# A change to a kernel

A Trainium2 kernel in raw Bass. Each change is traced through the code before it is run; then its result is given, and at the end why.

## The inputs

From the reference program:

~~~python
D_MODEL = 2048
BATCH = 1
SEQ = 256
DEPTH = 2
CHUNK = 64
Q_BLOCK = 128
HEAD_DIM = 128
N_HEADS = D_MODEL // HEAD_DIM
H_SB = N_HEADS // 3
H_FOX = N_HEADS // 3
H_DIFF = N_HEADS - H_SB - H_FOX
MIX_WIDTH = N_HEADS * HEAD_DIM
DIFF_HALF = HEAD_DIM // 2
N_IN = 3 * MIX_WIDTH + H_FOX
N_EXPERTS = 16
N_GROUPS = 4
EXPERTS_PER_GROUP = N_EXPERTS // N_GROUPS
TOP_K = 2
D_EXPERT = D_MODEL // 4
EPS = 1e-6
kernel_name = 'hybrid_diff_sb_fox_groupmoe_trunk'
_drawn_inputs = setup_inputs
def setup_inputs(seed: int = 0) -> dict:
    key = jax.random.key(seed)
    ks = jax.random.split(key, 24)
    f32 = jnp.float32
    nrm = lambda k, shape, sc: jax.random.normal(k, shape, f32) * sc
    gain = lambda k, shape: 1.0 + 0.02 * jax.random.normal(k, shape, f32)
    res_scale = (2.0 * DEPTH) ** -0.5
    return {
        'x': jax.random.normal(ks[0], (BATCH, SEQ, D_MODEL), f32),
        'attn_norm': gain(ks[1], (DEPTH, D_MODEL)),
        'w_in': nrm(ks[2], (DEPTH, D_MODEL, N_IN), D_MODEL ** -0.5),
        'b_forget': jax.random.uniform(ks[3], (DEPTH, H_FOX), f32, 1.0, 6.0),
        'qnorm_diff': gain(ks[4], (DEPTH, DIFF_HALF)),
        'knorm_diff': gain(ks[5], (DEPTH, DIFF_HALF)),
        'lam_q1': nrm(ks[6], (DEPTH, DIFF_HALF), 0.1),
        'lam_k1': nrm(ks[7], (DEPTH, DIFF_HALF), 0.1),
        'lam_q2': nrm(ks[8], (DEPTH, DIFF_HALF), 0.1),
        'lam_k2': nrm(ks[9], (DEPTH, DIFF_HALF), 0.1),
        'subln_diff': gain(ks[10], (DEPTH, HEAD_DIM)),
        'onorm_sb': gain(ks[11], (DEPTH, HEAD_DIM)),
        'qnorm_fox': gain(ks[12], (DEPTH, HEAD_DIM)),
        'knorm_fox': gain(ks[13], (DEPTH, HEAD_DIM)),
        'onorm_fox': gain(ks[14], (DEPTH, HEAD_DIM)),
        'w_out': nrm(ks[15], (DEPTH, MIX_WIDTH, D_MODEL), MIX_WIDTH ** -0.5 * res_scale),
        'ffn_norm': gain(ks[16], (DEPTH, D_MODEL)),
        'w_router': nrm(ks[17], (D_MODEL, N_EXPERTS), D_MODEL ** -0.5),
        'router_bias': nrm(ks[18], (N_EXPERTS,), 0.01),
        'w_gate': nrm(ks[19], (DEPTH, N_EXPERTS, D_MODEL, D_EXPERT), D_MODEL ** -0.5),
        'w_up': nrm(ks[20], (DEPTH, N_EXPERTS, D_MODEL, D_EXPERT), D_MODEL ** -0.5),
        'w_down': nrm(ks[21], (DEPTH, N_EXPERTS, D_EXPERT, D_MODEL), D_EXPERT ** -0.5 * res_scale),
    }
def setup_inputs(seed=0):
    import zlib
    import numpy as np
    out = dict(_drawn_inputs(seed))
    spreads = {}
    factors = {}
    for name, (base, spread) in spreads.items():
        noise = np.random.default_rng([zlib.crc32(name.encode()), seed]).standard_normal(out[name].shape)
        drawn = base * np.exp(spread * noise) if base else spread * noise
        out[name] = jnp.asarray(drawn.astype(out[name].dtype))
    for name, factor in factors.items():
        out[name] = (out[name] * factor).astype(out[name].dtype)
    return out
~~~

## The kernel

This version passes the check below. Parts that the changes do not touch are left out, as marked.

~~~python
from contextlib import ExitStack, contextmanager
import numpy as np
import concourse.bass as bass
from concourse import mybir
F32 = mybir.dt.float32
F32R = mybir.dt.float32r
I32 = mybir.dt.int32
U32 = mybir.dt.uint32
ALU = mybir.AluOpType
ACT = mybir.ActivationFunctionType
AX = mybir.AxisListType.X
P = 128
D, SEQ, DEPTH = 2048, 256, 2
NT = SEQ // P
NC = D // P
HD = 128
# ... lines 17 to 20 left out
FPAD = HC + 1
NE, NG, F = 16, 4, D // 4
EG = NE // NG
EPS = 1e-6
SLOTS = P // 2
STACK = 2 * SLOTS
BIG = 1e30
NOWHERE = 1048576.0
COLS = 512
UNIT = 4 * COLS
HALF = UNIT // 2
PART = 2 * D * F // (P * UNIT)
# ... lines 33 to 36 left out
RAW = 4
DEEP = 8
CUT = 4
DEEP_CUT = 6
# ... lines 41 to 51 left out
Q_AT = [3 * HD * i if i < LATE else 3 * HD * LATE + 2 * HD * (i - LATE) for i in range(NH)]
K_AT = [q + HD for q in Q_AT]
V_AT = [3 * HD * i + 2 * HD if i < LATE else 3 * HD * LATE + HD * (2 * (NH - LATE) + i - LATE) for i in range(NH)]
SPAN = P + SEQ
# ... lines 56 to 79 left out
def steps_at(after, late=None):
    at = {}
# ... lines 82 to 98 left out
for _g in range(NH // 2):
    PAIR.setdefault(max(n for n, h in OUT.items() if 2 * min(_g, 6) in h or 2 * _g + 1 in h) + 1, []).append(_g)
PAIR[max(PAIR)] = [6, 7]
# ... lines 102 to 125 stand in the diff
    t = np.zeros((P, CONST), np.float32)
    i, j = np.arange(P)[:, None], np.arange(P)[None, :]
# ... lines 128 to 135 left out
    q = np.concatenate([np.broadcast_to(i, (P, P)), np.broadcast_to(i + P, (P, SEQ))], 1)
    k = np.concatenate([np.arange(P), np.arange(SEQ)])[None, :]
# ... lines 138 to 163 left out
class Tally:
# ... lines 165 to 174 left out
    def due(self, k, n=1):
        e = self.e
        self.n[k] = self.n.get(k, 0) + n
        if k in self.reg:
            if k not in self.base:
                self.base[k] = e.snap(self.reg[k])
            value = self.base[k] + self.n[k]
        else:
            a, b = FIXED[k]
            value = self.start.get(k, 0) + self.n[k] + self.layer * a
            if b:
                if "rounds" not in self.base:
                    self.base["rounds"] = e.snap(self.rounds)
                value = value + self.base["rounds"] * b
        return value
# ... lines 190 to 193 left out
    def ahead(self, k, n):
        value = self.due(k, n)
        self.n[k] -= n
        return value
# ... lines 198 to 244 left out
def trunk(nc, x_in, in_units, forget_w, out_units, expert_units, norms, small_in, const_in, router_in,
          rows_dram, picks_dram, out):
    with ExitStack() as ctx:
# ... lines 248 to 251 left out
        bank = [ctx.enter_context(nc.psum_tensor(f"bank{i}", [P, COLS], F32)) for i in range(8)]
        x = sb("x", [P, NT, D])
        xh = sb("xh", [P, NC, SEQ], F32R)
# ... lines 255 to 265 left out
        actT = sb("actT", [P, F // P, 3 * SLOTS], F32R)
# ... lines 267 to 285 left out
        def table(at, width, form=None, **sizes):
# ... lines 287 to 300 left out
        ident, after, upto = cst("ident"), cst("after"), cst("upto")
        before, ones = cst("before"), cst("ones")
# ... lines 303 to 307 left out
        ring = [raw[:, j, :] for j in range(RAW)] + [spare[:, j * UNIT:(j + 1) * UNIT] for j in range(DEEP - RAW)]
        gathered = [spare[0:SLOTS, (4 + b) * D:(5 + b) * D] for b in range(2)]
        picked = [spare[:, 4 * D:5 * D], spare[:, 5 * D:6 * D], rows[:, 1, :], wide[:, :]]
        last_rows = rows[SLOTS:STACK, 0, :]
        back = [table(192, P), table(852, P)]
        spare_cut = xl[:, :, :].rearrange("p (k c) n -> p k (c n)", k=4)
        high = [wh[:, j, :] for j in range(CUT)] + [spare_cut[:, j, :] for j in range(2)]
        low = [wl[:, j, :] for j in range(CUT)] + [spare_cut[:, 2 + j, :] for j in range(2)]
# ... lines 316 to 321 stand in the diff
        turned_qk_bank, score_bank, middle_bank = bank[4], (bank[5], bank[6]), bank[7]
        out_bank = [middle_bank] * LATE + [bank[m] for m in (4, 6, 4, 6, 4, 6, 5, 7)]
        turned_w = wT[:, :, :].rearrange("p a n -> p (a n)")
        wide_act = turned_w[:, 0:F]
        gate_act = turned_w[:, F:F + 4 * SLOTS]
        act = turned_qk[:, 592:592 + 4 * SLOTS]
        S = {n: sem(n) for n in (
            "start_landed const_landed x_landed out_stored router_ready hi_ready lo_ready cut_free block_out "
            "xt_banked xt_hi xt_lo gate_out gate_turned up_out up_turned sigmoid act_ready act_hi act_lo "
            "out_ready out_free proj_free "
            "act_done dve_done fence").split() + [k for k in FIXED if k not in ("cut_free", "block_out", "raw_landed5", "raw_landed7")]}
# ... lines 333 to 343 left out
        def _(e):
# ... lines 345 to 370 left out
            for j in range(4):
                e.wait_ge(S["x_cols"], t_.due("x_cols") + 4 * DEPTH)
# ... lines 373 to 377 left out
        def _(e):
            t_ = tally(e, start={"out_ready": 1},
                       counted=("xt_banked", "out_ready", "scattered0", "scattered1"))
            for layer in t_.layers():
# ... lines 382 to 387 left out
                for k in range(2):
                    e.dma_start(picks_dram[k * SEQ:(k + 1) * SEQ, :], x_in).then_inc(S["picks_filled"], 16)
# ... lines 390 to 405 left out
                def scatter(k):
                    e.wait_ge(S["out_ready"], t_.due("out_ready"))
# ... lines 408 to 417 left out
                with t_.one_round():
# ... lines 419 to 445 left out
                    e.wait_ge(S["out_ready"], t_.due("out_ready", NE - LAST))
        @block.scalar
        def _(e):
            act_ = nc.scalar.activation
            t_ = tally(e, start={"block_out": 2}, counted=(
                "cut_free", "block_out", *(f"raw_landed{j}" for j in range(DEEP)),
                "xt_banked", "gate_turned", "act_ready", "out_free", "act_done"))
            normed = [i for j in sorted(NORMED) for i in NORMED[j]]
            def cut(h, slots=RAW, first=0):
                j = (first + h // 2) % slots
                if h % 2 == 0:
                    e.wait_ge(S[f"raw_landed{j}"], t_.due(f"raw_landed{j}", 16))
# ... lines 458 to 469 stand in the diff
                    ins = act_(rows[:, t, cols], x[:, t, cols], ACT.Square, accum_out=stat[:, 0, t, at:at + 1])
                return ins
            def turned_hi(g, gain, m):
                e.wait_ge(S["t_banked"], t_.due("t_banked"))
                for c in (2 * g, 2 * g + 1):
                    last = act_(xh[:, c, :], bank[m][:, c % 2 * SEQ:(c % 2 + 1) * SEQ], ACT.Copy,
# ... lines 476 to 482 left out
            act_(rt[:, :, 0:NE], router_raw, ACT.Copy).then_inc(S["router_ready"], 1)
            e.wait_ge(S["router_ready"], 2)
            e.wait_ge(S["x_landed"], 16 * NT)
            for layer in t_.layers():
# ... lines 487 to 495 left out
                def stick_scores(i):
# ... lines 497 to 500 left out
                    act_(score[:, b, 1, :], score_bank[0][:, 0:SPAN], ACT.Abs).then_inc(S["act_done"], 1)
                    act_(score[:, b, 0, :], score_bank[0][:, 0:SPAN], ACT.Copy).then_inc(S["z_ready"], 1)
# ... lines 503 to 518 left out
                def turned(i):
                    if KIND[i] == "b":
                        e.wait_ge(S["sum_ready"], t_.due("sum_ready"))
                        act_(score[:, i % 2, 1, :], score[:, i % 2, 1, :], ACT.Exp).then_inc(S["a_ready"], 1)
# ... lines 523 to 526 left out
                    act_(weights[i], middle_bank[:, 0:SPAN], ACT.Copy).then_inc(S["wT_ready"], 1)
# ... lines 528 to 538 left out
                def head_squares(j):
                    e.wait_ge(S["block_out"], t_.by("block_out", j + 1))
                    for i in NORMED[j]:
                        if i != normed[0]:
                            e.wait_ge(S["sq_ready"], t_.by("sq_ready", normed.index(i)))
                        parts = 4 if KIND[i] == "a" else 2
                        for t in range(NT):
                            for k in range(parts):
                                at, n = Q_AT[i] + k * (2 * HD // parts), 2 * HD // parts
                                to = t * 2 * HD + k * n
# ... lines 549 to 551 left out
                def during(n):
                    if n in (5, 6):
                        if n == 5:
                            e.wait_ge(S["x_ready"], t_.due("x_ready", NT))
                        ins = square_rows(slice(0, D), 0, (n - 5,))
                        if n == 6:
                            ins.then_inc(S["rows_squared"], 1)
                    if n == 7:
                        e.wait_ge(S["lam_dots"], t_.due("lam_dots"))
                        act_(lam[:, 0:2], lam[:, 0:2], ACT.Exp).then_inc(S["lam_exp"], 1)
                    if n == 17:
                        e.wait_ge(S["f_ready"], t_.due("f_ready"))
                        act_(logf[:, 1, :, :], logf[:, 1, :, :], ACT.Exp).then_inc(S["act_done"], 1)
                        e.wait_ge(S["act_done"], t_.due("act_done"))
                        act_(logf[:, 1, :, :], logf[:, 1, :, :], ACT.Ln, bias=1.0).then_inc(S["f_log"], 1)
# ... lines 567 to 570 left out
                    if n == 20:
                        e.wait_ge(S["d_turned"], t_.due("d_turned"))
                        act_(ndcT[:, :], bank[6][0:HC, 0:SEQ], ACT.Copy, scale=-1.0).then_inc(S["dT_ready"], 1)
# ... lines 574 to 592 left out
                    if n == HALVES - 4:
                        e.wait_ge(S["block_out"], t_.by("block_out", NBLOCKS - 1))
                        square_rows(slice(0, D - COLS), 1)
                for g in range(NC // 2):
                    turned_hi(g, layer_gain(0), 4 + g % 4)
                    cut(g)
                    if g == 3:
                        e.wait_ge(S["small_landed"], t_.due("small_landed", 32))
                        act_(fc[:, :, 0:FPAD], fcr[:, :, :], ACT.Copy).then_inc(S["f_hi"], 1)
# ... lines 602 to 607 left out
                square_rows(slice(D - COLS, D), 0).then_inc(S["rows_squared"], 1)
                for g in range(6, 8):
                    turned_hi(g, layer_gain(1), 4 + g % 4)
                e.wait_ge(S["r_summed"], t_.due("r_summed"))
                act_(route[:, 0, :, :], route[:, 0, :, :], ACT.Exp, scale=-1.0).then_inc(S["r_exp"], 1)
                def rows_hi(b, g, m=7):
# ... lines 614 to 619 stand in the diff
                    e.wait_ge(S["gate_turned"], t_.due("gate_turned"))
# ... lines 621 to 630 stand in the diff
                        e.wait_ge(S["out_free"], t_.due("out_free"))
                    ins = act_(expert_out[b][:, k * COLS:(k + 1) * COLS], bank[2 + k][0:SLOTS, :], ACT.Copy,
                               scale=slots[0:SLOTS, bass.ds(n, 1), 2:3].rearrange("p a b -> p (a b)"))
                    if k == 3:
                        ins.then_inc(S["out_ready"], 1)
# ... lines 636 to 684 stand in the diff
        def _(e):
            mm = nc.tensor.matmul
            t_ = tally(e, start={"lo_ready": 2 * DEEP},
                       counted=("lo_ready", "block_out", "xt_lo", "gate_out", "up_out", "act_lo", "out_ready",
                                "gather_landed0", "gather_landed1"))
            def three(out, at, tok, rh, rl, start, stop):
                mm(out, xh[:, at, tok], rh, start=start, stop=False)
                mm(out, xh[:, at, tok], rl, start=False, stop=False)
                return mm(out, xl[:, at, tok], rh, start=False, stop=stop)
# ... lines 694 to 714 left out
            def half(n):
# ... lines 716 to 725 left out
                last.then_inc(S["cut_free"], 1)
# ... lines 727 to 780 left out
            def output(i):
                at, w = V_AT[i], weights[i]
                if i in (LATE, LATE + 4):
                    e.wait_ge(S["block_out"], t_.ahead("block_out", 1))
# ... lines 785 to 797 left out
            def turn_gathered(b, g, m=7):
                if g == 0:
                    e.wait_ge(S[f"gather_landed{b}"], t_.due(f"gather_landed{b}", 16))
                if m == 7:
                    e.wait_ge(S["xt_lo"], t_.due("xt_lo"))
                t_.fence()
                for c in range(8):
                    at = (8 * g + c) * P
                    last = e.transpose(bank[m][:, c * SLOTS:(c + 1) * SLOTS], gathered[b][:, at:at + P],
                                       ident[0:SLOTS, 0:SLOTS])
                last.then_inc(S["xt_banked"], 1)
            def turn_act(at, out, turned):
                e.wait_ge(S[out], t_.due(out))
                for k in range(F // P):
                    last = mm(bank[6][:, at + k * SLOTS:at + (k + 1) * SLOTS], wide_act[:, k * P:(k + 1) * P],
                              cst("fold"), start=True, stop=True)
                last.then_inc(S[turned], 1)
            def up_half(b, m, h, j):
                e.wait_ge(S["lo_ready"], t_.due("lo_ready"))
                for c in range(2):
                    k = slice(c * COLS, (c + 1) * COLS)
                    mm(bank[m][:, :], stacked[b][:, 2 * h + c, :], high[j][:, k], start=(h + c == 0),
                       stop=False)
# ... lines 821 to 838 stand in the diff
                    e.wait_ge(S["chosen_ready"], t_.due("chosen_ready"))
                for k in experts:
                    for t in range(NT):
                        last = mm(bank[4][0:SLOTS, 4 * k:4 * k + 4], chosen[:, t, k, :], info[:, t, k, :],
                                  start=(t == 0), stop=(t == NT - 1))
                if experts[-1] == NE - 1:
                    pair = [chosen[:, t, LAST:NE, :].rearrange("p n s -> p (n s)") for t in range(NT)]
                    for t in range(NT):
                        mm(bank[4][:, 4 * NE:4 * NE + 4], pair[t], info[:, t, NE - 1, :], start=(t == 0),
# ... lines 848 to 850 left out
                if experts[-1] in (FIRST - 1, NE - 1):
                    last.then_inc(S["slot_banked"], 1)
# ... lines 853 to 880 stand in the diff
            e.wait_ge(S["router_ready"], 2)
            for layer in t_.layers():
                def forget(n):
# ... lines 884 to 890 left out
                    if n == 18:
                        e.wait_ge(S["logf_ready"], t_.due("logf_ready"))
                        for t in range(NT):
                            for u in range(t + 1):
                                last = mm(bank[6][:, t * HC:(t + 1) * HC], upto if u == t else ones,
# ... lines 896 to 904 left out
                def next_rows(h):
                    if h >= 4:
                        at_least("t_lo", NC + h - 3)
                    if h == 4:
                        e.wait_ge(S["block_out"], t_.ahead("block_out", 1))
# ... lines 910 to 913 left out
                for g in range(NC // 2):
                    if g % 2 == 0:
                        e.wait_ge(S["x_cols"], t_.due("x_cols"))
# ... lines 917 to 921 left out
                for n in range(4, HALVES):
# ... lines 923 to 936 left out
                    for g in MIXED.get(n, ()):
                        at_least("mix_scaled", g + 1)
                        if g in (0, 4):
                            e.wait_ge(S["block_out"], t_.ahead("block_out", 1))
# ... lines 941 to 953 left out
                for t in range(NT):
                    for u in range(t + 1):
                        mm(bank[5][:, t * NE:(t + 1) * NE], before if u == t else ones, route[:, 7, u, :],
                           start=(u == 0), stop=(u == t))
                for t in range(NT):
                    last = mm(bank[5][:, NT * NE:(NT + 1) * NE], ones, route[:, 7, t, :],
                              start=(t == 0), stop=(t == NT - 1))
                last.then_inc(S["rank_banked"], 1)
                with t_.one_round():
                    e.sem_inc(S["cut_free"], DEEP_CUT - CUT)
                    e.wait_ge(S["out_ready"], t_.ahead("out_ready", 1))
                    list_slots(range(FIRST))
                    for g in range(2):
# ... lines 967 to 981 stand in the diff
            v = nc.vector
            t_ = tally(e, start={"cut_free": CUT, "block_out": 2}, tells=False,
                       counted=("hi_ready", "xt_hi", "sigmoid", "act_hi", "up_turned", "dve_done"))
            def cut(h, slots=RAW, first=0):
                e.wait_ge(S["hi_ready"], t_.due("hi_ready"))
# ... lines 987 to 994 stand in the diff
            def inverse_root(st, a, b, scale, to=None):
                ms, y, r = st[:, 0, :, a:b], st[:, 1, :, a:b], st[:, 2, :, a:b]
                for k, (c, d) in scale.items():
# ... lines 998 to 1006 left out
                for k in range(3):
# ... lines 1008 to 1012 left out
                    done = r if to is None else to
# ... lines 1014 to 1044 left out
            e.sem_inc(S["x_cols"], 4)
            e.sem_inc(S["again_read"], 4)
            e.sem_inc(S["out_ready"], 1)
# ... lines 1048 to 1053 left out
            for layer in t_.layers():
                e.sem_inc(S["x_cols"], 4)
# ... lines 1056 to 1061 left out
                def scales():
# ... lines 1063 to 1067 left out
                    for k in range(2):
                        ins = v.tensor_tensor_reduce(out=scratch, in0=vec[:, 2 * k, :], in1=vec[:, 2 * k + 1, :],
                                                     scale=1.0, scalar=0.0, op0=ALU.mult, op1=ALU.add,
                                                     accum_out=lam[:, k:k + 1])
                        if k == 0:
                            ins.then_inc(S["dve_done"], 1)
                            e.wait_ge(S["dve_done"], t_.due("dve_done"))
                    ins.then_inc(S["lam_dots"], 1)
                def lam_all():
                    e.wait_ge(S["lam_exp"], t_.due("lam_exp"))
                    v.tensor_tensor(lam[:, 2:3], lam[:, 0:1], lam[:, 1:2], ALU.subtract).then_inc(S["dve_done"], 1)
# ... lines 1079 to 1091 left out
                def head_norms(j):
# ... lines 1093 to 1101 left out
                    for i in heads:
                        n = NORM_AT[i + 1] - NORM_AT[i]
                        for t in range(NT):
                            ins = scaled_heads(proj[:, t, Q_AT[i]:Q_AT[i] + 2 * HD],
                                               stat[:, 2, t, NORM_AT[i]:NORM_AT[i + 1]], n)
                    ins.then_inc(S["qk_ready"], 1)
                def forget():
                    e.wait_ge(S["f_banked"], t_.due("f_banked"))
                    e.wait_ge(S["const_landed"], 16)
                    for t in range(NT):
                        ins = v.scalar_tensor_tensor(out=logf[:, 0, t, :], in0=bank[4 + t][:, 0:HC],
                                                     scalar=rx[:, t:t + 1], in1=sml("bf"),
                                                     op0=ALU.mult, op1=ALU.add)
                    ins.then_inc(S["dve_done"], 1)
                    e.wait_ge(S["dve_done"], t_.due("dve_done"))
                    for t in range(NT):
                        ins = v.scalar_tensor_tensor(out=logf[:, 0, t, :], in0=bank[4 + t][:, FPAD:FPAD + HC],
                                                     scalar=rx[:, t:t + 1], in1=logf[:, 0, t, :],
                                                     op0=ALU.mult, op1=ALU.add)
                    ins.then_inc(S["dve_done"], 1)
# ... lines 1122 to 1130 left out
                def stick_keep(i):
# ... lines 1132 to 1134 left out
                    v.scalar_tensor_tensor(out=w, in0=z, scalar=0.0, in1=w, op0=ALU.min,
                                           op1=ALU.subtract).then_inc(S["dve_done"], 1)
                    e.wait_ge(S["dve_done"], t_.due("dve_done"))
                    v.tensor_tensor(z, w, z, ALU.subtract).then_inc(S["dve_done"], 1)
# ... lines 1139 to 1149 left out
                def row_max(i):
# ... lines 1151 to 1158 left out
                    if g == "a":
                        slope = 2.0 ** (-8.0 * (h + 1) / HA)
                        for k in range(2):
                            ins = v.scalar_tensor_tensor(out=score[:, b, k, :], in0=cst("ndist"), scalar=slope,
                                                         in1=score_bank[k][:, 0:SPAN], op0=ALU.mult, op1=ALU.add)
                    else:
# ... lines 1165 to 1168 left out
                        ins = v.scalar_tensor_tensor(out=s[:, 2 * P:SPAN], in0=lg[:, 2 * P:SPAN],
                                                     scalar=dcum[:, 1, h:h + 1], in1=cst("causal"),
                                                     op0=ALU.add, op1=ALU.add)
                    ins.then_inc(S["dve_done"], 1)
                    e.wait_ge(S["dve_done"], t_.due("dve_done"))
                    for t, r in enumerate(ROWS):
                        ins = v.tensor_reduce(soft[:, m, 0, 2 * t:2 * t + ns], score[:, b, 0:ns, r], AX, ALU.max)
                    ins.then_inc(S["dve_done"], 1)
# ... lines 1177 to 1180 left out
                def weigh(i):
# ... lines 1182 to 1192 left out
                    for t, r in enumerate(ROWS):
                        ins = v.tensor_scalar(score[:, b, 1, r], score[:, b, 1, r],
                                              soft[:, m, 3, 2 * t + 1:2 * t + 2], None, ALU.mult)
                    ins.then_inc(S["dve_done"], 1)
                    e.wait_ge(S["dve_done"], t_.due("dve_done"))
                    for t, r in enumerate(ROWS):
                        ins = v.scalar_tensor_tensor(out=score[:, b, 0, r], in0=score[:, b, 0, r],
                                                     scalar=soft[:, m, 3, 2 * t:2 * t + 1],
                                                     in1=score[:, b, 1, r], op0=ALU.mult, op1=ALU.subtract)
                    ins.then_inc(S["weights_ready"], 1)
                def out_norms(first, end):
                    at_least("o_ready", 2 * end)
                    inverse_root(out_stat, 2 * first, 2 * end, {HD: (2 * first, 2 * end)})
                    for g in range(first, end):
                        k = slice(2 * g, 2 * g + 2)
                        for t in range(NT):
                            ins = scaled_heads(rows[:, t, 2 * g * HD:(2 * g + 2) * HD], out_stat[:, 2, t, k], 2)
                        ins.then_inc(S["mix_scaled"], 1)
# ... lines 1211 to 1262 left out
                e.wait_ge(S["cut_free"], t_.due("cut_free", HALVES))
# ... lines 1264 to 1284 left out
                for t in range(NT):
                    ins = v.tensor_scalar(route[:, 0, t, :], bank[t][:, NE:2 * NE], stat[:, 2, t, 0:1], None,
                                          ALU.mult)
                ins.then_inc(S["dve_done"], 1)
                e.wait_ge(S["dve_done"], t_.due("dve_done"))
                for t in range(NT):
                    ins = v.scalar_tensor_tensor(out=route[:, 0, t, :], in0=bank[t][:, 0:NE],
                                                 scalar=stat[:, 2, t, 0:1], in1=route[:, 0, t, :],
                                                 op0=ALU.mult, op1=ALU.add)
                ins.then_inc(S["r_summed"], 1)
# ... lines 1295 to 1367 left out
                def rows_lo(b, g, m=7):
                    e.wait_ge(S["xt_hi"], t_.due("xt_hi"))
                    k = slice(8 * g, 8 * g + 8)
                    v.tensor_tensor(stacked[b][:, k, SLOTS:STACK], bank[m][:, :].rearrange("p (c n) -> p c n", n=SLOTS),
                                    stacked[b][:, k, 0:SLOTS].bitcast(F32), ALU.subtract).then_inc(S["xt_lo"], 1)
# ... lines 1373 to 1375 left out
                def gated():
                    e.wait_ge(S["dve_done"], t_.due("dve_done"))
# ... lines 1378 to 1388 stand in the diff
                                    cst("slot").unsqueeze(1).unsqueeze(1).to_broadcast([P, NT, b - a, SLOTS]),
                                    route[:, 3, :, a:b].unsqueeze(3).to_broadcast([P, NT, b - a, SLOTS]),
                                    ALU.is_equal).then_inc(S["chosen_ready"], 1)
                def tables(a, b):
# ... lines 1393 to 1402 left out
                    for k, at in ((0, tok_at), (1, put_at)):
                        c = min(b, LAST)
                        ins = v.scalar_tensor_tensor(out=at[s, a:c, 0], in0=slots[s, a:c, k], scalar=-1.0,
                                                     in1=pick[s, 0, a:c], op0=ALU.add, op1=ALU.add)
                    ins.then_inc(S["tables_ready"], 1)
# ... lines 1408 to 1423 left out
                def add_picks(k):
                    e.wait_ge(S[f"picks_landed{k}"], t_.due(f"picks_landed{k}", 16 * NT))
                    for t in range(NT):
                        v.scalar_tensor_tensor(out=x[:, t, :], in0=picked[NT * k + t],
                                               scalar=in_round[:, k, t:t + 1], in1=x[:, t, :],
                                               op0=ALU.mult, op1=ALU.add).then_inc(S["dve_done"], 1)
                def add_last(j):
                    e.wait_ge(S["joined"], t_.due("joined"))
                    c = slice(j * COLS, (j + 1) * COLS)
                    for t in range(NT):
                        ins = v.tensor_tensor(x[:, t, c], bank[JOIN_BANK[j] + t][:, :], x[:, t, c], ALU.add)
                    ins.then_inc(S["x_cols"], 1)
                def ask_again():
# ... lines 1437 to 1440 left out
                    e.wait_ge(S["dve_done"], t_.due("dve_done"))
                    v.tensor_scalar(again[0:1, 0:1], more[0:1, 0:1], 0.0, None, ALU.is_gt)\
# ... lines 1443 to 1483 stand in the diff
                    for j in range(4):
                        add_last(j)
                    e.wait_ge(S["x_cols"], t_.due("x_cols", 0) + 12)
# ... lines 1487 to 1489 left out
def kernel(x, attn_norm, w_in, b_forget, qnorm_diff, knorm_diff, lam_q1, lam_k1, lam_q2, lam_k2,
# ... lines 1491 to 1497 left out
    def by_columns(w):
        lead, n = w.shape[:-2], w.shape[-1] // COLS
        w = w.reshape(-1, D // (4 * P), 4, P, n, COLS)
        return np.ascontiguousarray(w.transpose(0, 4, 1, 3, 2, 5)).reshape(*lead, n * (D // (4 * P)), P, UNIT)
    columns = [None] * (3 * NH)
    for i, (g, h) in enumerate(HEADS):
        for k, at in enumerate((Q_AT[i], K_AT[i], V_AT[i])):
            columns[at // HD] = np.arange(HD) + QKV[g][k] + h * HD
    head_rows = np.concatenate([np.arange(HD) + (MIX[g] + h) * HD for g, h in HEADS])
    gate, up, down = by_columns(w_gate), by_columns(w_up), w_down.reshape(DEPTH, NE, F // P, P, UNIT)
# ... lines 1508 to 1514 stand in the diff
    forget = w_in[:, :, WIN:].reshape(DEPTH, NC, P, HC).transpose(0, 2, 1, 3)
    forget = np.concatenate([forget, np.zeros((DEPTH, P, NC, FPAD - HC), np.float32)], 3)
# ... lines 1517 to 1547 left out
~~~

## The check

Each version is built for the chip and then run in the instruction-level simulator with its race detector on. The run must end, and the outputs must be finite and agree with the reference within bounds. A version can fail by a data race, a semaphore race, a deadlock, NaN or inf, wrong values, a read of memory that it has not written, or a refusal by the build. The simulator fills memory that was never written with NaN and refuses most reads of bytes that still belong to an earlier tile. The race detector takes semaphore waits and drains, with what follows from them, as order. Queue order serves between TensorE's matmuls and transposes, except in the row-tile case below; on another engine it does not order a compute instruction's write after an earlier compute instruction's read, whatever the distance. It also counts as data races, when nothing orders them, two engines on one PSUM bank and 32-partition quadrant, reads included; two matmuls from different row tiles of one tiling mode into one bank and quadrant; and two Pool instructions in which different Q7 cores both read or both write the same 16 partitions, the cores being counted from each operand's start partition. A wait on an engine's compute instruction covers its earlier compute instructions. Most reads of SBUF or PSUM bytes last written under another tensor's name are refused, padding included.

## Change 1, to the kernel above

~~~diff
--- before.py
+++ after.py
@@ -102,24 +102,31 @@
 PAIR = {n: (g[0], g[-1] + 1) for n, g in PAIR.items() if g != [6]}
 MIXED = {91: (0,), 92: (1,), 93: (2,), 94: (3,), 97: (4,), 98: (5,), 100: (6, 7)}
 MIX_BANK = (0, 1, 0, 1, 2, 3, 2, 3)
-XT = {False: {PART + 3: 0, 2 * PART: 1}, True: {2: 0, PART: 1}}
+XT = {"mid": {PART + 3: 0, 2 * PART: 1}, "first": {2: 0, PART: 1}, "last": {}}
 XT_MOVE = {f: {h + DEEP_CUT + 1: g for h, g in at.items()} for f, at in XT.items()}
 FIRST = 2
 LISTED = {h: tuple(range(FIRST + 4 * i, min(NE, FIRST + 4 * i + 4))) for i, h in enumerate((1, 2, 3, 4))}
 TABLES = 9
-PLAN = {True: "g" * PART + "u" * PART, False: "gggguuggddggdduudduudduu", None: "d" * PART}
-GATED_AT = {first: PLAN[first].rindex("g") for first in (False, True)}
-GATE_OUT = {first: at + DEEP_CUT for first, at in GATED_AT.items()}
-GATE_SIGMOID = {False: GATE_OUT[False] + 2, True: GATE_OUT[True] + 1}
-GATE_SILU = {False: GATE_OUT[False] + 4, True: GATE_OUT[True] + 2}
-GATE_TURN = {first: at + 2 for first, at in GATED_AT.items()}
+PLAN = {"first": "g" * PART + "u" * PART, "mid": "gggguuggddggdduudduudduu",
+        "last": "g" * PART + "dd" + "u" * PART + "dddddd", "end": "d" * PART}
+GATED_AT = {kind: PLAN[kind].rindex("g") for kind in ("first", "mid", "last")}
+GATE_OUT = {"first": GATED_AT["first"] + DEEP_CUT, "mid": GATED_AT["mid"] + DEEP_CUT, "last": GATED_AT["last"] + 4}
+GATE_SIGMOID = {"first": GATE_OUT["first"] + 1, "mid": GATE_OUT["mid"] + 2, "last": GATE_OUT["last"] + 2}
+GATE_SILU = {"first": GATE_OUT["first"] + 2, "mid": GATE_OUT["mid"] + 4, "last": GATE_OUT["last"] + 2}
+GATE_TURN = {"first": GATED_AT["first"] + 2, "mid": GATED_AT["mid"] + 2, "last": GATE_OUT["last"] - 1}
 UP_OUT = DEEP_CUT - 1
 UP_TURN = 1
+UP_DONE = PLAN["last"].rindex("u")
+LAST_UP_OUT = UP_DONE + 2
+LAST_UP_TURN = UP_DONE + 1
+LAST_GATED = UP_DONE + 3
+LAST_ACT = UP_DONE + 5
 LAST = NE - 2
-JOIN_BANK = (0, 6, 0, 2)
-STORE = {PLAN[False].rindex("d") + DEEP_CUT - 3 * PART + k: n for n, k in enumerate((0, 1, 3, 5))}
-def part_slot(h, first=False):
-    return (h if first else h + 2 * PART) % DEEP_CUT
+END_BANK = (0, 1, 6, 7)
+JOIN_BANK = (4, 2, 0, 2)
+STORE = {PLAN["mid"].rindex("d") + DEEP_CUT - 3 * PART + k: n for n, k in enumerate((0, 1, 3, 5))}
+def part_slot(h, kind):
+    return (h if kind == "first" else h + 2 * PART) % DEEP_CUT
 def steps(table, n):
     return (table[n],) if n in table else ()
 def shape_constants():
@@ -316,6 +323,8 @@
         expert_out = [rows[0:SLOTS, b, :] for b in range(2)]
         stacked = [xh[:, b * (NC // 2):(b + 1) * (NC // 2), :].rearrange("p c (k n) -> p (c k) n", n=STACK)
                    for b in range(2)]
+        last_actT = xh[:, 0:3 * F // P * SLOTS // SEQ, :].rearrange("p c n -> p (c n)")\
+            .rearrange("p (k n) -> p k n", n=3 * SLOTS)
         weights = [wT[:, i % 2, :] if i < LATE
                    else proj[:, i % 2, (i - LATE) // 2 * SPAN:((i - LATE) // 2 + 1) * SPAN] for i in range(NH)]
         squares = wide[:, 4 * SPAN:4 * SPAN + NT * 2 * HD]
@@ -458,12 +467,12 @@
                 e.wait_ge(S["cut_free"], t_.due("cut_free"))
                 act_(wh[:, h % CUT, :], ring[j][:, h % 2 * HALF:(h % 2 + 1) * HALF], ACT.Copy)\
                     .then_inc(S["hi_ready"], 1)
-            def part_cut(h, at, first=False):
+            def part_cut(h, at, kind):
                 j = (at + h // 2) % DEEP
                 if h % 2 == 0:
                     e.wait_ge(S[f"raw_landed{j}"], t_.due(f"raw_landed{j}", 16))
                 e.wait_ge(S["cut_free"], t_.due("cut_free"))
-                act_(high[part_slot(h, first)], ring[j][:, h % 2 * HALF:(h % 2 + 1) * HALF], ACT.Copy)\
+                act_(high[part_slot(h, kind)], ring[j][:, h % 2 * HALF:(h % 2 + 1) * HALF], ACT.Copy)\
                     .then_inc(S["hi_ready"], 1)
             def square_rows(cols, at, tiles=range(NT)):
                 for t in tiles:
@@ -614,6 +623,8 @@
                     e.wait_ge(S["xt_banked"], t_.due("xt_banked"))
                     act_(stacked[b][:, 8 * g:8 * g + 8, 0:SLOTS],
                          bank[m][:, :].rearrange("p (c n) -> p c n", n=SLOTS), ACT.Copy).then_inc(S["xt_hi"], 1)
+                def half_done(n, h):
+                    e.wait_ge(S["cut_free"], t_.ahead("cut_free", n + DEEP_CUT - h))
                 def gate_out():
                     act_(wide_act, bank[0][:, :], ACT.Copy).then_inc(S["gate_out"], 1)
                 def gate_sigmoid():
@@ -621,10 +632,10 @@
                     act_(gate_act, bank[6][:, 0:4 * SLOTS], ACT.Sigmoid).then_inc(S["sigmoid"], 1)
                 def up_out():
                     act_(wide_act, bank[1][:, :], ACT.Copy).then_inc(S["up_out"], 1)
-                def act_hi(places=(STACK, 0)):
+                def act_hi(places=(STACK, 0), to=actT):
                     e.wait_ge(S["act_ready"], t_.due("act_ready"))
                     for at in places:
-                        ins = act_(actT[:, :, at:at + SLOTS], act.rearrange("p (c n) -> p c n", n=SLOTS), ACT.Copy)
+                        ins = act_(to[:, :, at:at + SLOTS], act.rearrange("p (c n) -> p c n", n=SLOTS), ACT.Copy)
                     ins.then_inc(S["act_hi"], 1)
                 def store(b, k, n):
                     if k == 0:
@@ -636,49 +647,52 @@
                 def last_store(k):
                     if k == 0:
                         e.wait_ge(S["out_free"], t_.due("out_free"))
-                    act_(last_rows[:, k * COLS:(k + 1) * COLS], bank[2 + k][SLOTS:STACK, :], ACT.Copy,
+                    act_(last_rows[:, k * COLS:(k + 1) * COLS], bank[END_BANK[k]][SLOTS:STACK, :], ACT.Copy,
                          scale=last_weight[SLOTS:STACK, 2:3]).then_inc(S["last_out"], 1)
-                def step(b, k, first=False, last=False, stores=True):
-                    at = 0 if first or b == 1 else 4
-                    for h in range(len(PLAN[first])):
-                        part_cut(h, at, first)
-                        if h == DEEP_CUT - 1 and first:
+                def step(b, k, kind, stores=True):
+                    at = 0 if kind == "first" or b == 1 else 4
+                    for h in range(len(PLAN[kind])):
+                        part_cut(h, at, kind)
+                        if h == DEEP_CUT - 1 and kind == "first":
                             for g in range(2):
                                 rows_hi(0, g, (7, 5)[g])
-                        if h == UP_OUT and not first:
+                        if h == UP_OUT and kind != "first":
                             up_out()
-                        if h == UP_OUT + 2 and not first:
+                        if h == UP_OUT + 2 and kind != "first":
                             act_hi()
-                        if h == GATE_OUT[first]:
+                        if h == GATE_OUT[kind]:
+                            if kind == "last":
+                                half_done(GATED_AT[kind], h)
                             gate_out()
-                        if h == GATE_SIGMOID[first]:
+                        if h == GATE_SIGMOID[kind]:
                             gate_sigmoid()
-                        if h in XT_MOVE[first] and not last:
-                            rows_hi(1 - b, XT_MOVE[first][h])
+                        if h in XT_MOVE[kind]:
+                            rows_hi(1 - b, XT_MOVE[kind][h])
                         if h in STORE and stores:
                             store(b, STORE[h], k - 2)
+                        if h == LAST_UP_OUT and kind == "last":
+                            half_done(UP_DONE, h)
+                            up_out()
+                        if h == LAST_ACT and kind == "last":
+                            act_hi((SLOTS,), last_actT)
                 with t_.one_round():
-                    step(0, 0, first=True, stores=False)
-                    step(1, 1, stores=False)
+                    step(0, 0, "first", stores=False)
+                    step(1, 1, "mid", stores=False)
                     with t_.loop(e.Fori(0, NE // 2 - 2)) as i:
-                        step(0, i * 2 + 2)
-                        step(1, i * 2 + 3)
-                    step(0, NE - 2)
-                    step(1, NE - 1, last=True)
+                        step(0, i * 2 + 2, "mid")
+                        step(1, i * 2 + 3, "mid")
+                    step(0, NE - 2, "mid")
+                    step(1, NE - 1, "last")
                     t_.decide()
                     for h in range(PART):
-                        part_cut(h, 4)
-                        if h in (UP_OUT - 2, UP_OUT - 1):
-                            store(0, h - UP_OUT + 2, NE - 2)
-                        if h == UP_OUT:
-                            up_out()
-                            for k in (2, 3):
-                                store(0, k, NE - 2)
-                            act_hi((SLOTS,))
-                    e.wait_ge(S["cut_free"], t_.ahead("cut_free", DEEP_CUT))
+                        part_cut(h, 4, "end")
+                    for k in range(4):
+                        store(0, k, NE - 2)
+                    for k in range(4):
+                        if k % 2 == 0:
+                            half_done(PART - 2 + k // 2, PART - 1)
+                        last_store(k)
                     t_.due("cut_free", DEEP_CUT - CUT)
-                    for k in range(4):
-                        last_store(k)
                     e.wait_ge(S["last_out"], t_.due("last_out", 4))
                     e.sem_inc(S["out_ready"], 1)
         @block.tensor
@@ -821,18 +835,21 @@
                     last = mm(bank[m][:, :], stacked[b][:, 2 * h + c, :], low[j][:, k], start=False,
                               stop=(h == PART - 1 and c == 1))
                 last.then_inc(S["cut_free"], 1)
-            def down_half(h, j):
+            def down_half(h, j, end=False):
                 if h == 0:
-                    e.wait_ge(S["out_ready"], t_.due("out_ready"))
+                    if not end:
+                        e.wait_ge(S["out_ready"], t_.due("out_ready"))
                     e.wait_ge(S["act_lo"], t_.due("act_lo"))
                 e.wait_ge(S["lo_ready"], t_.due("lo_ready"))
                 k = h // 2
+                left_of = last_actT if end else actT
                 for c in range(2):
                     r = slice(c * COLS, (c + 1) * COLS)
-                    o = bank[2 + 2 * (h % 2) + c][:, :]
-                    mm(o, actT[:, k, 0:STACK], high[j][:, r], start=(k == 0), stop=False)
-                    mm(o, actT[:, k, 0:STACK], low[j][:, r], start=False, stop=False)
-                    last = mm(o, actT[:, k, SLOTS:SLOTS + STACK], high[j][:, r], start=False, stop=(k == 3))
+                    n = 2 * (h % 2) + c
+                    o = bank[END_BANK[n] if end else 2 + n][:, :]
+                    mm(o, left_of[:, k, 0:STACK], high[j][:, r], start=(k == 0), stop=False)
+                    mm(o, left_of[:, k, 0:STACK], low[j][:, r], start=False, stop=False)
+                    last = mm(o, left_of[:, k, SLOTS:SLOTS + STACK], high[j][:, r], start=False, stop=(k == 3))
                 last.then_inc(S["cut_free"], 1)
             def list_slots(experts):
                 if experts[0] in (0, FIRST):
@@ -853,28 +870,31 @@
             def join():
                 for j in range(4):
                     e.wait_ge(S["last_out"], t_.due("last_out"))
-                    if j == 2:
-                        e.wait_ge(S["x_cols"], t_.ahead("x_cols", 1) + 4)
+                    if j == 3:
+                        e.wait_ge(S["x_cols"], t_.ahead("x_cols", 2) + 4)
                     for t in range(NT):
                         last = mm(bank[JOIN_BANK[j] + t][:, :], back[t],
                                   rows[:, 0, j * COLS:(j + 1) * COLS], start=True, stop=True)
                     last.then_inc(S["joined"], 1)
-            def step(b, first=False, last=False):
-                for h, part in enumerate(PLAN[first]):
-                    n = PLAN[first][:h].count(part)
+                e.wait_ge(S["out_ready"], t_.due("out_ready"))
+            def step(b, kind):
+                for h, part in enumerate(PLAN[kind]):
+                    n = PLAN[kind][:h].count(part)
                     if part == "d":
-                        down_half(n, part_slot(h, first))
+                        down_half(n, part_slot(h, kind))
                     else:
-                        up_half(b, "gu".index(part), n, part_slot(h, first))
-                    if first and h in LISTED:
+                        up_half(b, "gu".index(part), n, part_slot(h, kind))
+                    if kind == "first" and h in LISTED:
                         list_slots(LISTED[h])
-                    if h == UP_TURN and not first:
+                    if h == UP_TURN and kind != "first":
                         turn_act(4 * SLOTS, "up_out", "up_turned")
-                    if h == GATE_TURN[first]:
+                    if h == GATE_TURN[kind]:
                         turn_act(0, "gate_out", "gate_turned")
-                    if h in XT[first] and not last:
-                        turn_gathered(1 - b, XT[first][h])
-                if not last:
+                    if h in XT[kind]:
+                        turn_gathered(1 - b, XT[kind][h])
+                    if h == LAST_UP_TURN and kind == "last":
+                        turn_act(4 * SLOTS, "up_out", "up_turned")
+                if kind != "last":
                     e.wait_ge(S["xt_lo"], t_.ahead("xt_lo", 1))
             e.sem_inc(S["cut_free"], CUT)
             e.wait_ge(S["start_landed"], 32)
@@ -967,15 +987,14 @@
                         turn_gathered(0, g, (7, 5)[g])
                     e.wait_ge(S["xt_lo"], t_.due("xt_lo"))
                     e.wait_ge(S["xt_lo"], t_.ahead("xt_lo", 1))
-                    step(0, first=True)
+                    step(0, "first")
                     with t_.loop(e.Fori(0, NE // 2 - 1)):
-                        step(1)
-                        step(0)
-                    step(1, last=True)
+                        step(1, "mid")
+                        step(0, "mid")
+                    step(1, "last")
                     t_.decide()
-                    turn_act(4 * SLOTS, "up_out", "up_turned")
                     for h in range(PART):
-                        down_half(h, part_slot(h))
+                        down_half(h, part_slot(h, "end"), end=True)
                     join()
         @block.vector
         def _(e):
@@ -987,8 +1006,8 @@
                 v.tensor_tensor(wl[:, h % CUT, :],
                                 ring[(first + h // 2) % slots][:, h % 2 * HALF:(h % 2 + 1) * HALF],
                                 wh[:, h % CUT, :].bitcast(F32), ALU.subtract).then_inc(S["lo_ready"], 1)
-            def part_cut(h, at, first=False):
-                j = part_slot(h, first)
+            def part_cut(h, at, kind):
+                j = part_slot(h, kind)
                 e.wait_ge(S["hi_ready"], t_.due("hi_ready"))
                 v.tensor_tensor(low[j], ring[(at + h // 2) % DEEP][:, h % 2 * HALF:(h % 2 + 1) * HALF],
                                 high[j].bitcast(F32), ALU.subtract).then_inc(S["lo_ready"], 1)
@@ -1378,11 +1397,11 @@
                     e.wait_ge(S["up_turned"], t_.due("up_turned"))
                     v.tensor_tensor(act, gate_act, bank[6][:, 4 * SLOTS:8 * SLOTS], ALU.mult)\
                         .then_inc(S["act_ready"], 1)
-                def act_lo(places=(SLOTS,), hi=0):
+                def act_lo(places=(SLOTS,), hi=0, to=actT):
                     e.wait_ge(S["act_hi"], t_.due("act_hi"))
                     for at in places:
-                        ins = v.tensor_tensor(actT[:, :, at:at + SLOTS], act.rearrange("p (c n) -> p c n", n=SLOTS),
-                                              actT[:, :, hi:hi + SLOTS].bitcast(F32), ALU.subtract)
+                        ins = v.tensor_tensor(to[:, :, at:at + SLOTS], act.rearrange("p (c n) -> p c n", n=SLOTS),
+                                              to[:, :, hi:hi + SLOTS].bitcast(F32), ALU.subtract)
                     ins.then_inc(S["act_lo"], 1)
                 def choose(a, b):
                     v.tensor_tensor(chosen[:, :, a:b, :],
@@ -1443,41 +1462,42 @@
                         .then_inc(S["again_ready"], 1)
                     v.tensor_scalar(R(3), R(3), -float(SLOTS), None, ALU.add).then_inc(S["dve_done"], 1)
                     e.wait_ge(S["dve_done"], t_.due("dve_done"))
-                def step(b, first=False, last=False):
-                    at = 0 if first or b == 1 else 4
-                    for h in range(len(PLAN[first])):
-                        part_cut(h, at, first)
-                        if h == DEEP_CUT - 1 and first:
+                def step(b, kind):
+                    at = 0 if kind == "first" or b == 1 else 4
+                    for h in range(len(PLAN[kind])):
+                        part_cut(h, at, kind)
+                        if h == DEEP_CUT - 1 and kind == "first":
                             for g in range(2):
                                 rows_lo(0, g, (7, 5)[g])
                             choose(FIRST, NE)
-                        if h == TABLES and first:
+                        if h == TABLES and kind == "first":
                             tables(FIRST, NE)
                             last_tables()
                             ask_again()
-                        if h == UP_OUT + 1 and not first:
+                        if h == UP_OUT + 1 and kind != "first":
                             gated()
-                        if h == UP_OUT + 3 and not first:
+                        if h == UP_OUT + 3 and kind != "first":
                             act_lo()
-                        if h == GATE_SILU[first]:
+                        if h == GATE_SILU[kind]:
                             gate_silu()
-                        if h in XT_MOVE[first] and not last:
-                            rows_lo(1 - b, XT_MOVE[first][h])
+                        if h in XT_MOVE[kind]:
+                            rows_lo(1 - b, XT_MOVE[kind][h])
+                        if h == LAST_GATED and kind == "last":
+                            gated()
+                        if h == LAST_ACT and kind == "last":
+                            act_lo((0, STACK), SLOTS, last_actT)
                 with t_.one_round():
                     choose(0, FIRST)
                     tables(0, FIRST)
-                    step(0, first=True)
+                    step(0, "first")
                     with t_.loop(e.Fori(0, NE // 2 - 1)):
-                        step(1)
-                        step(0)
-                    step(1, last=True)
+                        step(1, "mid")
+                        step(0, "mid")
+                    step(1, "last")
                     t_.decide()
                     for h in range(PART):
-                        part_cut(h, 4)
-                        if h == UP_OUT:
-                            gated()
-                            act_lo((0, STACK), SLOTS)
-                            add_picks(0)
+                        part_cut(h, 4, "end")
+                    add_picks(0)
                     e.wait_ge(S["dve_done"], t_.due("dve_done", NT))
                     add_picks(1)
                     e.wait_ge(S["dve_done"], t_.due("dve_done", NT))
@@ -1508,7 +1528,7 @@
     experts = [gate[:, 0], up[:, 0]]
     for k in range(1, NE):
         taken = {"g": iter(range(F // P)), "u": iter(range(F // P)), "d": iter(range(F // P))}
-        for part in PLAN[False][::2]:
+        for part in PLAN["mid" if k < NE - 1 else "last"][::2]:
             n = next(taken[part])
             experts.append({"g": gate[:, k], "u": up[:, k], "d": down[:, k - 1]}[part][:, n:n + 1])
     experts = np.concatenate(experts + [down[:, NE - 1]], 1)
~~~

### Trace

1. Hunks in order.
- Tables: PART = 2·2048·512/(128·2048) = 8. Kinds become first/mid/last/end. `JOIN_BANK` goes from (0,6,0,2) to (4,2,0,2); `END_BANK` is new.
- `last_actT`: a view of `xh` chunks 0..2.
- ACT: `part_cut` takes a kind; `half_done` is new; `act_hi` takes `to`; `last_store` reads `END_BANK`; `step` and the end order change.
- PE: `down_half(end)` skips `out_ready`; `join` waits on `x_cols` at j=3 and takes `out_ready` at its end; the last up turn moves.
- DVE: `act_lo` takes `to`; the last `gated`/`act_lo` move into `step`; `add_picks(0)` follows the cuts.
- Host: unit order for expert 15.

2. Numbers. "last" = g×8, dd, u×8, d×6, which is 24 halves like "mid" (8 g, 8 u, 8 d).
- last: GATED_AT 7, GATE_OUT 11, SIGMOID 13, SILU 13, GATE_TURN 10, UP_DONE 17, UP_TURN 18, UP_OUT 19, GATED 20, ACT 22.
- first: 7, 13, 14, 15, 9. mid: 11, 17, 19, 21, 13. Both equal the old values.
- `STORE` = {3:0, 4:1, 6:2, 8:3}.
- Slots for mid, last and end are (h+16)%6. Since 24%6 = 0, the rotation continues across steps.

3. Do the weights arrive in the consumed order? `PLAN["last"][::2]` gives g,g,g,g,d,u,u,u,u,d,d,d. Every run has even length, so each UNIT serves two halves of one kind. `d` takes `down[:, k - 1]`, expert 14. Order and total agree with the consumers.

4. What does `half_done(n, h)` reach? After `part_cut(h)` the awaited count means half h-6 is finished, so adding n+6-h means half n. At h=11: +2, half 7. At h=19: +4, half 17. At the end: `half_done(6, 7)` is +5 and `half_done(7, 7)` is +6. `ahead` restores the count, and `t_.due("cut_free", DEEP_CUT - CUT)` remains. The arithmetic holds.

5. Gate path of expert 15, step last. PE finishes g in bank 0 at h=7. ACT at h=11 waits for half 7, then copies bank 0 to `wide_act`. That buffer's earlier reader, PE's turn at h=1, is covered by `cut_free`. PE after h=10 waits `gate_out`; ACT's h=11 needs only half 7, so there is no cycle. The turn writes bank 6 columns 0..255. DVE's expert-14 `gated` read of bank 6 came at h=6, and PE had waited `lo_ready` for half 10. ACT's sigmoid at 13 waits `gate_turned`. It overwrites `gate_act`, whose reader at h=6 was covered by `act_ready` at h=7. DVE silu at 13 follows.

6. Up path. Bank 1 was read by ACT at h=5, and PE's turn at h=1 waits `up_out`, so the u writes at h=10..17 come after it. ACT at 19 waits for half 17 and copies. PE after half 18 waits that `up_out`, then writes bank 6 columns 256..511. DVE's silu read is covered by `lo_ready` of half 18; ACT's sigmoid read by `up_out`. DVE at 20 waits `up_turned`; ACT at 22 waits `act_ready`; DVE at 22 waits `act_hi`. Each awaited instruction needs only cuts already issued: no loop of waits. PE takes two `up_out` in this step (1, 18) against two increments (5, 19).

7. Does DVE's write of `act` at h=20 race its own read at h=8? `gated` first waits `dve_done`. The body of `gate_silu` is left out, so which instruction increments it is unseen; but `up_turned` at h=20 comes from PE after `lo_ready` of half 18, issued by DVE later than h=8. That wait covers the read.

8. `last_actT` size: 3·4·64/256 = 3 chunks, 768 = 4·192 elements, under the name `xh`, dtype F32R. It overlays `stacked[0]`, last read by PE in step 14. ACT writes it at h=22 after `cut_free` for half 16 of step 15, so those reads are over. XT for "last" is empty, so nothing refills `stacked[0]`; expert 15 reads `stacked[1]`, chunks 8..15. Layout: hi at 64..127, lo at 0..63 and 128..191. Every column that `0:STACK` and `SLOTS:SLOTS+STACK` read is written. Output rows 64..127 sum hi·high + hi·low + lo·high, the intended product.

9. Meanwhile `actT` holds expert 14 until h=23, and no write to it falls in step last after h=8. In a further round, `rows_hi` overwrites `stacked[0]` only after `xt_banked` from PE, later than the end's matmuls. `rows_lo` follows `xt_hi`.

10. End banks: even halves use 0 and 1, odd halves 6 and 7. Without `out_ready`, what holds PE's first write? `act_lo`. It covers DVE's bank 6 read at 20 and, through `act_hi`, ACT's copies at 11 and 19 and its sigmoid. Bank 7's readers finished in step 14, with `xt_lo` awaited. Accumulation starts at k=0 per bank, and no other group shares those banks.

11. Stores of expert 14 read banks 2..5 after `part_cut(7)`, whose count means half 1 of the end, past h=23. PE then writes only 0, 1, 6, 7. `last_store(0/1)` read banks 0, 1 after half 6 while half 7 writes 6, 7; `last_store(2/3)` read 6, 7 after half 7. There is no shared bank.

12. Join. j=0 waits `last_out` 1, behind all four stores, so rows 0..63 of `rows[:,0]` and banks 4, 5 are ready. j=1 writes 2, 3 while ACT may read 6. j=2 writes 0, 1 after three `last_out`; ACT may read 7. j=3 rewrites 2, 3, read by `add_last(1)`. Layer 0: DVE has added 4+4 = 8 to `x_cols`; PE consumed 4, so `ahead(2)+4` = 10, the second `add_last`. That is exact.

13. Does the new use of banks 4, 5 collide with `list_slots` in bank 4, or the bank 5 transposes, of a following round? PE passed j=3 only after `add_last(0)` and `add_last(1)`, which end the reads of 4, 5. The same wait covers the next layer's transposes in 4 and 5. Banks 0 and 1 are rewritten in a following round only after `lo_ready`, which DVE issues after `add_last(3)`.

14. `out_ready`: PE takes 15 in steps plus one in `join`, 16 as before. The last value, 16, counts the initial one and the stores of experts 0..14, all before `last_out`. ACT adds one more, 17, which the next round's `ahead` awaits. The Pool queue's counts are untouched.

15. DVE's `add_picks(0)` now follows all the cuts. It waits for a DMA whose issuing lines are left out; the printed waits there are on `out_ready`, unchanged in number. Whether left-out lines still index `PLAN` or `XT` with booleans cannot be seen.

16. Weighing: no printed place fails. The riskiest new access is the `last_actT` overlay on `stacked[0]`, closed by `e.wait_ge(S["cut_free"], t_.due("cut_free"))` in `part_cut`. Next is the reuse of banks 2, 3 in `join`, closed by `t_.ahead("x_cols", 2) + 4`. The forecast is a pass, with the remaining doubt in the left-out lines.

Verdict before the run: it passes the check (chance of passing: 88 in 100).

### Result

The version passed the check. It also gave the right result on a Trainium2 chip.

## Why change 1 passed

A near version failed with a data race:

~~~text
PsumBankConflict: PSUM bank conflict (core 0): PE WRITE(bank4) and the earlier DVE READ(bank4) both use PSUM bank 4, partitions 0-31, and nothing orders them: the earlier instruction is DVE instruction #1134 and engine PE is only synchronized with DVE instructions through #1133.
Prior Instruction I-16116 : DVE TensorTensor wait:S[joined]>=R[DVE_tmp_16113] out=[dt.float32@x_set+512:[[4096, 128], [1, 512]]] in=[dt.float32@bank4_set:[[512, 128], [1, 512]], dt.float32@x_set+512:[[4096, 128], [1, 512]]] op=AluOpType.add 
[cut]
~~~

From that version to this one:

~~~diff
--- before.py
+++ after.py
@@ -124,5 +124,5 @@
 LAST = NE - 2
 END_BANK = (0, 1, 6, 7)
-JOIN_BANK = (2, 4, 0, 6)
+JOIN_BANK = (4, 2, 0, 2)
 STORE = {PLAN["mid"].rindex("d") + DEEP_CUT - 3 * PART + k: n for n, k in enumerate((0, 1, 3, 5))}
 def part_slot(h, kind):
@@ -871,4 +871,6 @@
                 for j in range(4):
                     e.wait_ge(S["last_out"], t_.due("last_out"))
+                    if j == 3:
+                        e.wait_ge(S["x_cols"], t_.ahead("x_cols", 2) + 4)
                     for t in range(NT):
                         last = mm(bank[JOIN_BANK[j] + t][:, :], back[t],
~~~

The easiest place to break is the join's choice of banks. `add_last(0)` and `add_last(1)` read what `join()` wrote, and PE later starts on banks 4 and 5 again with few waits on DVE.

With `JOIN_BANK = (2, 4, 0, 6)`, banks 4 and 5 belonged to j=1. The message shows `add_last(1)`, t=0: it reads bank 4 and writes `x` from column 512. PE was ordered only through #1133, which by the printed order is `add_last(0)`, t=1. The cut text does not name the PE write. It is likely the next layer's transposes, which use bank `4 + g % 4` after a single `x_cols` wait.

`JOIN_BANK = (4, 2, 0, 2)` gives banks 4 and 5 to j=0. Since j=3 rewrites banks 2 and 3, the new line `e.wait_ge(S["x_cols"], t_.ahead("x_cols", 2) + 4)` holds PE until `add_last(1)` is done. In layer 0 that is 4+2+4 = 10, against DVE's 8 plus two. It also orders all reads of banks 4 and 5 before PE leaves the join.

The deciding rule, from the check and the PSUM skill page: two engines on one bank and quadrant need an order, reads included.

The trace in hindsight. The forecast was right. Steps 12 and 13 decided it: the wait value 10 at j=3, and its second effect of ending DVE's reads of banks 4 and 5 before PE reuses them. The near version fails on just that kind of reuse. The recounts hold: PE takes 15+1 = 16 of `out_ready`, `half_done` adds 2, 4, 5 and 6, and `STORE` is {3, 4, 6, 8}. Steps 7 and 15 rested partly on left-out lines: the body of `gate_silu`, the Pool queue's DMAs and any remaining boolean keys. The pass settles the keys and shows no unordered access there in the tested run. A further round and its `x_cols` values stay not shown by the printed result.

To carry over. When a change reassigns PSUM banks at the end of a phase, find the next phase's first write to each bank and count which evacuation its wait covers. A wait for the first of several increments does not cover a bank read by the second.
